# A change to a kernel

A Trainium2 kernel in raw Bass. Each change is traced through the code before it is run; then its result is given, and at the end why.

## The inputs

From the reference program:

~~~python
D_MODEL = 1024
BATCH = 1
SEQ = 256
DEPTH = 2
HEAD_DIM = 64
N_BRANCH = 4
BRANCH_WIDTH = D_MODEL // N_BRANCH
N_META = 16
BLOCK = 128
N_FRONT_PAD = BLOCK - N_META
SB_HEADS = BRANCH_WIDTH // HEAD_DIM
GLA_HEADS = BRANCH_WIDTH // HEAD_DIM
GLA_DK = HEAD_DIM // 2
GLA_DV = HEAD_DIM
GLA_LOW_RANK = 16
GLA_GATE_NORMALIZER = 16.0
ML_HEADS = BRANCH_WIDTH // HEAD_DIM
ML_DH = HEAD_DIM
CONV_WIDTH = 4
RET_HEADS = BRANCH_WIDTH // HEAD_DIM
RET_DH = HEAD_DIM
D_FF = -(-8 * D_MODEL // (3 * 256)) * 256
ROPE_BASE = 10000.0
NORM_EPS = 1e-6
IN_SPLIT_SIZES = (
    BRANCH_WIDTH, BRANCH_WIDTH, BRANCH_WIDTH,
    GLA_HEADS * GLA_DK, GLA_HEADS * GLA_DK, GLA_HEADS * GLA_DV,
    GLA_HEADS * GLA_DV, GLA_LOW_RANK,
    2 * BRANCH_WIDTH, BRANCH_WIDTH, ML_HEADS, ML_HEADS, BRANCH_WIDTH,
    BRANCH_WIDTH, BRANCH_WIDTH, BRANCH_WIDTH, BRANCH_WIDTH,
    N_BRANCH * D_MODEL,
)
IN_WIDTH = sum(IN_SPLIT_SIZES)
kernel_name = "hybrid_sb_gla_mlstm_retnet_block"
def setup_inputs(seed: int = 0) -> dict:
    key = jax.random.key(seed)
    ks = jax.random.split(key, 24)
    def nrm(k, shape, scale):
        return jax.random.normal(k, shape, F32) * scale
    def gain(k, shape):
        return 1.0 + 0.02 * jax.random.normal(k, shape, F32)
    return {
        'x': nrm(ks[0], (BATCH, SEQ, D_MODEL), 1.0),
        'meta_tokens': nrm(ks[1], (N_META, D_MODEL), 1.0),
        'norm_mix_pre': gain(ks[2], (DEPTH, D_MODEL)),
        'norm_mix_post': gain(ks[3], (DEPTH, D_MODEL)),
        'norm_ffn_pre': gain(ks[4], (DEPTH, D_MODEL)),
        'norm_ffn_post': gain(ks[5], (DEPTH, D_MODEL)),
        'w_in': nrm(ks[6], (DEPTH, D_MODEL, IN_WIDTH), D_MODEL ** -0.5),
        'gla_w_gate_up': nrm(ks[7], (DEPTH, GLA_LOW_RANK, GLA_HEADS * GLA_DK), GLA_LOW_RANK ** -0.5),
        'gla_b_gate': nrm(ks[8], (DEPTH, GLA_HEADS * GLA_DK), 0.1),
        'gla_norm': gain(ks[9], (DEPTH, GLA_HEADS * GLA_DV)),
        'ml_conv': nrm(ks[10], (DEPTH, CONV_WIDTH, 2 * BRANCH_WIDTH), CONV_WIDTH ** -0.5),
        'ml_b_i': nrm(ks[11], (DEPTH, ML_HEADS), 0.1),
        'ml_b_f': jnp.linspace(3.0, 6.0, ML_HEADS, dtype=F32)[None, :] + nrm(ks[12], (DEPTH, ML_HEADS), 0.1),
        'ml_norm': gain(ks[13], (DEPTH, BRANCH_WIDTH)),
        'ret_norm': gain(ks[14], (DEPTH, BRANCH_WIDTH)),
        'w_branch': nrm(ks[15], (DEPTH, N_BRANCH, BRANCH_WIDTH, D_MODEL), BRANCH_WIDTH ** -0.5),
        'b_merge': nrm(ks[16], (DEPTH, N_BRANCH, D_MODEL), 0.1),
        'w_out': nrm(ks[17], (DEPTH, D_MODEL, D_MODEL), D_MODEL ** -0.5),
        'ffn_w_gate': nrm(ks[18], (DEPTH, D_MODEL, D_FF), D_MODEL ** -0.5),
        'ffn_w_up': nrm(ks[19], (DEPTH, D_MODEL, D_FF), D_MODEL ** -0.5),
        'ffn_w_down': nrm(ks[20], (DEPTH, D_FF, D_MODEL), D_FF ** -0.5),
    }
def setup_inputs(seed=0):
    import zlib
    import numpy as np
    out = dict(_drawn_inputs(seed))
    spreads = {}
    factors = {'norm_ffn_post': 2.962,
     'gla_norm': 16.744,
     'ml_b_i': 64.0,
     'ml_norm': 18.404,
     'ret_norm': 18.164}
    for name, (base, spread) in spreads.items():
        noise = np.random.default_rng([zlib.crc32(name.encode()), seed]).standard_normal(out[name].shape)
        drawn = base * np.exp(spread * noise) if base else spread * noise
        out[name] = __import__('jax').numpy.asarray(drawn.astype(out[name].dtype))
    for name, factor in factors.items():
        out[name] = (out[name] * factor).astype(out[name].dtype)
    return out
~~~

## The kernel

This version passes the check below. Parts that the changes do not touch are left out, as marked.

~~~python
from contextlib import ExitStack
import numpy as np
import concourse.bass as bass
from concourse import mybir
F32 = mybir.dt.float32
F32R = mybir.dt.float32r
ALU = mybir.AluOpType
ACT = mybir.ActivationFunctionType
ds = bass.ds
P = 128
D = 1024
KT = D // P
DEPTH = 2
# ... lines 14 to 17 left out
HD = 64
DFF = 2816
FT = DFF // P
# ... lines 21 to 33 left out
MIX = [("small", None, "small"), ("mqk0", C_MQK, "two"), ("mqk1", C_MQK + 256, "two"), ("gr", C_GR, "two"),
# ... lines 35 to 38 left out
MIX_NO = {name: n for n, (name, _, _) in enumerate(MIX)}
TILES_OF = {"small": 1, "two": 2, "v": 3}
# ... lines 41 to 44 left out
NLOGIT, NBRANCH, NOUT, NGU, NDOWN = 16, 4, 4, FT, 12
GROUPS = len(MIX) + NLOGIT + NBRANCH + NOUT + NGU + NDOWN
DOWN_K = (8, 8, 6)
CONSTS = [("ident", 128), ("mean", 128), ("eps", 1), ("negtri", 128), ("negones", 128), ("perm", 128), ("negtri0", 32),
# ... lines 49 to 54 left out
def constants():
# ... lines 56 to 58 left out
    c["mean"][:] = 1.0 / D
# ... lines 60 to 67 left out
    q0 = np.arange(T)[None, :]
# ... lines 69 to 77 left out
    half = HD // 2
    freq = (10000.0 ** (-np.arange(half, dtype=np.float32) / half)).astype(np.float32)
# ... lines 80 to 82 left out
    other = np.where(p % HD < half, p + half, p - half)
# ... lines 84 to 94 left out
PROJECT = [("group", "small"), ("group", "mqk0"), ("gate",), ("group", "mqk1"), ("silu_tables",), ("group", "gr"), ("conv", 0), ("group", "rg"),
# ... lines 96 to 134 left out
    5: [("values", 0, 0), ("gla_scores0",)],
    6: [("values", 0, 1), ("gla_scores", 0), ("gla_scores", 1)],
    7: [("gla_scores", 2), ("gla_scores", 3)],
    8: [("values", 1, 0)],
    9: [("values", 1, 1), ("ml_exponent0",), ("ml_scores0",), ("ml_exponent", 0), ("ml_scores", 0)],
    10: [("ml_exponent", 1), ("ml_scores", 1)],
    11: [("ml_exponent", 2), ("ml_scores", 2)],
    12: [("ml_exponent", 3), ("ml_scores", 3)],
    13: [("ml_den",)],
    14: [("values", 2, 0)],
    15: [("values", 2, 1), ("ret_scores0",), ("ret_scores", 0), ("ret_scores", 1)],
    16: [("ret_scores", 2), ("ret_scores", 3)],
    17: [("values", 3, 0)],
    18: [("values", 3, 1)],
    19: [("headsum",)],
    20: [("headbc", 0)],
    21: [("headbc", 1)],
    23: [("headbc", 2)],
    24: [("headbc", 3)],
    25: [("headbc", 4)],
    26: [("headbc", 5)],
# ... lines 156 to 162 stand in the diff
    def free(n):
        nonlocal done
        for _ in range(n):
            done += 1
            signal.append(("tile", done, 1))
    def last_of(used, before=0):
        nonlocal halves
        halves += before + used
        signal.append(("half", halves, used))
    free(KT + DEPTH)
    for _ in range(DEPTH):
        f = {}
        def stage(name):
            f[name] = len(signal)
        stage("norm0"), free(1)
        for step in STEPS:
            stage(step)
            if step[0] == "group":
                kind = KIND[step[1]]
                if kind == "two":
                    last_of(1), last_of(1)
# ... lines 184 to 186 left out
            elif step[0] == "logit":
                last_of(1)
            elif step[0] in ("gate", "rot", "headsum", "headbc"):
# ... lines 190 to 194 left out
        stage("gu"), [last_of(1) for _ in range(2 * NGU)]
# ... lines 196 to 199 left out
        first.append(f)
# ... lines 201 to 203 left out
    return first, signal, out_first
def build(nc, x, meta_tokens, norm_mix_pre, norm_mix_post, norm_ffn_pre, norm_ffn_post, w_in, gla_w_gate_up,
          gla_b_gate, gla_norm, ml_conv, ml_b_i, ml_b_f, ml_norm, ret_norm, w_branch, b_merge, w_out,
          ffn_w_gate, ffn_w_up, ffn_w_down, consts, out):
    TILE, SIGNAL, TILE_OUT = plan_tiles()
    with ExitStack() as ctx:
# ... lines 210 to 219 left out
        xh = sb("xh", [P, KT, T], F32R)
        xl = sb("xl", [P, KT, T], F32R)
# ... lines 222 to 254 left out
        mix_spec = [("sbq", [P, 2, T]), ("sbk", [P, 2, T]), ("rq", [P, 2, T]), ("rk", [P, 2, T]),
# ... lines 256 to 258 left out
                    ("small", [P, T]), ("gwork", [P, T]), ("cum", [P, T]), ("gwork2", [P, T]),
# ... lines 260 to 268 left out
        M.update(zip([n for n, _ in gla_spec], made))
# ... lines 270 to 272 left out
        (ah, al, silu_g, prod), end = tenants(b0, [("ah", [P, FT, T], F32R), ("al", [P, FT, T], F32R),
                                                   ("silu_g", [P, 2, T], F32), ("prod", [P, 2, T], F32)])
        assert end <= b0 + 4 * words
        (acc, half, term), end2 = tenants(e1 + 4 * 8 * T, [("acc", [P, 2, T], F32), ("half", [P, 2, T], F32),
# ... lines 277 to 281 left out
        banks = ctx.enter_context(nc.psum_tensor("banks", [P, 8, 512], F32))
# ... lines 283 to 296 left out
        names = """sq_summed silu_ready silu_scaled log_ready rstd_ready xn_ready xh_ready xl_ready post_scaled h_ready pad_set
# ... lines 298 to 301 left out
            branch_free half_ready merge_step mh_ready ml_ready ah_ready al_ready""".split()
        (sq_summed, silu_ready, silu_scaled, log_ready, rstd_ready, xn_ready, xh_ready, xl_ready, post_scaled, h_ready, pad_set,
# ... lines 304 to 307 left out
         branch_free, half_ready, merge_step, mh_ready, ml_ready, ah_ready, al_ready) = (per_layer(n) for n in names)
        G_MIX = [l * GROUPS for l in range(DEPTH)]
        G_LOGIT = [g + len(MIX) for g in G_MIX]
        G_BRANCH = [g + NLOGIT for g in G_LOGIT]
        G_OUT = [g + NBRANCH for g in G_BRANCH]
        G_GU = [g + NOUT for g in G_OUT]
        G_DOWN = [g + NGU for g in G_GU]
# ... lines 315 to 318 left out
        def wait_tile(eng, t, i=0, step=0):
            kind, n, _ = SIGNAL[t]
            per = SIGNAL[t + step][1] - n
            eng.wait_ge(tile_done if kind == "tile" else half_used, n + i * per)
        def wait_taken(eng, t, i=0, step=0):
            eng.wait_ge(bank_free[t % 2], t // 2 + 1 + i * (step // 2))
        def group_tile(l, name):
            return TILE[l][("group", name)]
# ... lines 327 to 330 left out
        def q_start(l):
            return META if l == DEPTH - 1 else 0
# ... lines 333 to 337 left out
        def _(sp):
            def load(g, src, i=0, step=0, nk=KT):
                if g >= 2:
                    sp.wait_ge(hi_ready, 2 * (g - 1) + i * (2 * step))
                    sp.wait_ge(lo_ready, 2 * (g - 1) + i * (2 * step))
# ... lines 343 to 349 left out
            for l in range(DEPTH):
                g = G_MIX[l]
                for name, c, kind in MIX:
                    if kind == "small":
# ... lines 354 to 365 left out
                with sp.Fori(0, NLOGIT // 2) as i:
                    for j in range(2):
                        load(G_LOGIT[l] + j, wm[:, :, ds(i * 512 + (C_MERGE + 256 * j), 256)], i, 2)
                with sp.Fori(0, NBRANCH // 2) as i:
                    for j in range(2):
                        load(G_BRANCH[l] + j, wb[:, :, ds(i * 512 + 256 * j, 256)], i, 2)
                with sp.Fori(0, NOUT // 2) as i:
                    for j in range(2):
                        load(G_OUT[l] + j, wo[:, :, ds(i * 512 + 256 * j, 256)], i, 2)
                with sp.Fori(0, NGU // 2) as i:
                    for j, w in enumerate((wg, wu)):
                        load(G_GU[l] + j, w[:, :, ds(i * 256, 256)], i, 2)
                with sp.Fori(0, 2) as i:
                    for j in range(6):
                        k = 8 * (j % 3)
                        nk = DOWN_K[j % 3]
                        load(G_DOWN[l] + j, wd[:, k:k + nk, ds(i * 512 + 256 * (j // 3), 256)], i, 6, nk)
            for n in range(4):
                half, b = n // 2, n % 2
                sp.wait_ge(out_rows, n + 1)
                sp.dma_start(out[0, b * P:(b + 1) * P, 512 * half:512 * half + 512],
                             otok[:, b, 512 * half:512 * half + 512]).then_inc(out_stored, 16)
            sp.wait_ge(out_stored, 64)
        @block.tensor
        def _(pe):
            mm = nc.tensor.matmul
            def open_tile(t, i=0, step=0):
                if t >= 2:
                    pe.wait_ge(bank_free[t % 2], t // 2 + i * (step // 2))
                return ring[t % 2]
            def close_tile(last, t):
                last.then_inc(tile_done if SIGNAL[t][0] == "tile" else half_used, SIGNAL[t][2])
            def use_half(g, c, i=0, step=0):
                pe.wait_ge(hi_ready, 2 * g + c + 1 + i * (2 * step))
                pe.wait_ge(lo_ready, 2 * g + c + 1 + i * (2 * step))
                return hi[g % 2], lo[g % 2]
            def product(dst, wh, wl, mh, ml, start, stop):
# ... lines 403 to 416 stand in the diff
                        mean(k)
                close_tile(last, t)
            def mean_square(l, n, q0):
                t = TILE[l][f"norm{n}"]
                ps = open_tile(t)
                def tile(k):
                    pe.wait_ge(sq_ready[l][n], k + 1)
                    last = mm(ps[:, 0:T - q0], cut["mean"], sq[:, k, q0:], start=k == 0, stop=k == KT - 1)
                    if k == KT - 1:
                        close_tile(last, t)
                if n == 2:
                    return tile
                if n == 0:
                    for k in range(KT):
                        tile(k)
                else:
                    pe.wait_ge(sq_summed[l], n // 2 * (KT - 2) + KT - 2)
                    tile(0)
                    tile(KT - 1)
            def group(l, name):
# ... lines 437 to 443 stand in the diff
                for b, tok in enumerate((0, KB1, KB2)):
                    ps = open_tile(t + b)
                    for k in range(KT):
                        last = product(ps[:, 0:256], xh[:, k, tok:tok + P], xl[:, k, tok:tok + P], wh[:, k, :], wl[:, k, :],
                                       k == 0, k == KT - 1)
                    close_tile(last, t + b)
            def gate(l):
                t = TILE[l][("gate",)]
                wait_taken(pe, group_tile(l, "small"))
                close_tile(mm(open_tile(t)[:, 0:T], wgate[:, l, :], M["small"][0:16, :], start=True, stop=True), t)
            def rot(l, i):
                name, t = ("rq", "rk")[i // 2], TILE[l][("rot", i)]
                wait_taken(pe, group_tile(l, name) + i % 2)
                close_tile(mm(open_tile(t)[:, 0:T], cut["perm"], M[name][:, i % 2, :], start=True, stop=True), t)
            def logit(l, j):
                features(TILE[l][("logit", j)], G_LOGIT[l] + j // 2, j % 2, xh, xl, q_start(l))
            def open_scores(l, mix, h):
                j = 4 * mix + h
                if j >= 2:
                    pe.wait_ge(sc_free[l], j - 1)
                return sc[j % 2]
# ... lines 465 to 565 left out
            def headsum(l):
                t = TILE[l][("headsum",)]
# ... lines 568 to 572 left out
            def headbc(l, p):
                t = TILE[l][("headbc", p)]
# ... lines 575 to 579 left out
                "sb_exponent": sb_exponent, "gla_scores0": gla_scores0, "gla_scores": gla_scores,
                "ml_exponent0": ml_exponent0, "ml_exponent": ml_exponent, "ml_scores0": ml_scores0,
                "ml_scores": lambda l, h: scores(l, ML, h, mq, mk), "ml_den": ml_den,
                "ret_scores0": ret_scores0, "ret_scores": lambda l, h: scores(l, RET, h, M["rq"], M["rk"]),
                "values": values,
            }
            def branch(l):
                q0 = q_start(l)
                for b in range(2):
                    wait_taken(pe, TILE[l][("logit", 2 * NLOGIT - 1)] - b)
                pe.wait_ge(yh_ready[l], 8)
                pe.wait_ge(yl_ready[l], 8)
                for m in range(KT):
                    wh, wl = use_half(G_BRANCH[l] + m // 2, m % 2)
                    if m >= 2:
                        pe.wait_ge(branch_free[l], m - 1)
                    c = m % 2 * P
                    for n in range(4):
                        for k in range(2):
                            last = product(branch_banks[m % 2][:, n, 0:T - q0], wh[:, 2 * n + k, c:c + P], wl[:, 2 * n + k, c:c + P],
                                           yh[:, 2 * n + k, q0:], yl[:, 2 * n + k, q0:], k == 0, k == 1)
# ... lines 601 to 627 stand in the diff
                        for c in range(2):
# ... lines 629 to 634 stand in the diff
                                               ah[:, kk, q0:], al[:, kk, q0:], kk == 0, kk == FT - 1)
                            if j % 3 == 2:
                                close_tile(last, tt)
                            else:
                                last.then_inc(half_used, 1)
            pe.wait_ge(first_loaded, 16)
            pe.wait_ge(meta_loaded, 16)
            for k in range(KT):
                pe.wait_ge(x_loaded[k // 4], 16)
                ps = open_tile(k)
                f = slice(k * P, k * P + P)
                nc.tensor.transpose(ps[:, 0:META], xt[0:META, 0, f], cut["ident"][0:META, 0:META])
                nc.tensor.transpose(ps[:, KB1:KB2], xt[:, 1, f], cut["ident"])
                close_tile(nc.tensor.transpose(ps[:, KB2:T], xt[:, 2, f], cut["ident"]), k)
            pe.wait_ge(par_loaded, 16 * 11)
            for l in range(DEPTH):
                t = KT + l
                close_tile(nc.tensor.transpose(open_tile(t)[:, 0:NPAR], prows[:, l, :], cut["ident"][0:NPAR, 0:NPAR]), t)
            for l in range(DEPTH):
                mean_square(l, 0, 0)
                if l == 0:
# ... lines 656 to 659 left out
                mean_square(l, 1, q_start(l))
                gate_up(l)
                down(l)
                mean_square(l, 3, q_start(l))
            for n, ps in enumerate((sc[0], sc[1], ex, k0)):
                half, b = n // 2, n % 2
                for c in range(4):
                    pe.wait_ge(h_ready[DEPTH - 1], KT + 4 * half + c + 1)
                    last = nc.tensor.transpose(ps[:, c * P:c * P + P], hT[:, 4 * half + c, META + b * P:META + b * P + P], cut["ident"])
                close_tile(last, TILE_OUT + n)
        @block.scalar
        def _(act):
            fn = nc.scalar.activation
            def round_half(n, i=0, step=0):
                if n >= 2 * G_END:
                    return
                g, c, k = n // 2, n % 2 * P, group_k(n // 2)
                act.wait_ge(raw_loaded[g % 2], 16 * (g // 2 + 1) + i * (4 * step))
                if g in G_MIX:
                    act.wait_ge(small_loaded, 32 * (G_MIX.index(g) + 1))
                if n >= 4:
                    act.wait_ge(half_used, n - 3 + i * step)
                fn(hi[g % 2][:, 0:k, c:c + P], raw[g % 2][:, 0:k, c:c + P], ACT.Copy).then_inc(hi_ready, 1)
# ... lines 683 to 685 left out
                if n == 2:
                    act.wait_ge(h_ready[l], k + 1)
                elif l:
                    act.wait_ge(h_ready[l - 1], KT + k + 1)
                else:
                    wait_taken(act, k)
                fn(sq[:, k, q0:], hT[:, k, q0:], ACT.Square).then_inc(sq_ready[l][n], 1)
            def root(l, n, q0):
                t = TILE[l][f"norm{n}"]
                wait_tile(act, t)
                taken(fn(rstd[:, q0:], ring[t % 2][:, 0:T - q0], ACT.Ln, bias=cut["eps"]), t)
                wait_taken(act, t)
                fn(rstd[:, q0:], rstd[:, q0:], ACT.Exp, scale=-0.5).then_inc(rstd_ready[l], 1)
            def round_x(l):
                for k in range(KT):
                    act.wait_ge(xn_ready[l], k + 1)
                    fn(xh[:, k, :], sq[:, k, :], ACT.Copy).then_inc(xh_ready[l], 1)
            def round_ffn_x(l, q0):
                for k in range(KT):
                    act.wait_ge(h_ready[l], k + 1)
                    fn(xh[:, k, q0:], hT[:, k, q0:], ACT.Copy, scale=par[:, l, R_FFNPRE + k:R_FFNPRE + k + 1]).then_inc(xh_ready[l], 1)
# ... lines 707 to 719 stand in the diff
                        ins = fn(M["small"][:], ps, ACT.Identity, bias=ifbias[:, l:l + 1])
                    elif name in ("mqk0", "mqk1"):
                        ins = fn(M["conv_in"][:, 2 * int(name[3]) + j, 3:], ps, ACT.Copy)
                    elif name == "gqk":
                        ins = fn((M["gq"], M["gk"])[j][:], ps, ACT.Copy, scale=(HD // 2) ** -0.5 if j == 0 else 1.0)
                    elif name in ("gr", "rg"):
                        ins = fn(M[name][:, j, :], ps, ACT.Silu)
                    elif name == "sbq":
                        ins = fn(M["sbq"][:, j, :], ps, ACT.Copy, scale=HD ** -0.5)
# ... lines 729 to 742 stand in the diff
                fn(M["mo"][:], M["mo"][:], ACT.Sigmoid).then_inc(mo_ready[l], 1)
            def gate_sigmoid(l, n):
                for j in (4 * n + 2, 4 * n + 3):
                    wait_taken(act, TILE[l][("logit", j)])
                v = gates[:, 4 * n:4 * n + 4, q_start(l):]
                fn(v, v, ACT.Sigmoid).then_inc(gates_ready[l], 1)
            def gate(l):
                t = TILE[l][("gate",)]
                wait_tile(act, t)
                taken(fn(M["gwork"][:], ring[t % 2][:, 0:T], ACT.Identity, bias=par[:, l, R_BGATE:R_BGATE + 1]), t)
            def conv_silu(l):
                for t in range(4):
                    act.wait_ge(conv_step[l], 12 + t + 1)
                    fn(M["mqk"][:, t, :], M["mqk"][:, t, :], ACT.Silu).then_inc(conv_done[l], 1)
            def softplus_part(dst, src, done, n, first_wait=None):
                if first_wait:
                    act.wait_ge(*first_wait)
                fn(dst, src, ACT.Abs).then_inc(done, 1)
                act.wait_ge(done, n + 1)
                fn(dst, dst, ACT.Exp, scale=-1.0).then_inc(done, 1)
                act.wait_ge(done, n + 2)
                fn(dst, dst, ACT.Ln, bias=1.0).then_inc(done, 1)
            def gla_soft_(l):
                softplus_part(M["gwork2"][:], M["gwork"][:], gla_soft[l], 0,
                              (bank_free[TILE[l][("gate",)] % 2], TILE[l][("gate",)] // 2 + 1))
            def ml_soft_(l):
                t = group_tile(l, "small")
                softplus_part(M["rows"][64:68, 0, :], M["small"][64:68, :], ml_soft[l], 0, (bank_free[t % 2], t // 2 + 1))
# ... lines 771 to 810 left out
            def head_rstd(l):
                r = M["rows"][0:12, 0, :]
                wait_taken(act, TILE[l][("headsum",)])
# ... lines 814 to 817 left out
                fn(yh[:, n, :], M["osb"][:, n, :], ACT.Copy).then_inc(yh_ready[l], 1)
            def y_plain(l):
                for n in range(2):
                    act.wait_ge(o_free[l], n + 1)
                    round_y(l, n)
            def y_rest(l, p):
                act.wait_ge(y_step[l], p + 1)
                round_y(l, NORM_ORDER[p])
            def tables(name):
                return lambda l: nc.scalar.preload_act_table_set(name)
            parts = {
                "group": group, "logit": logit, "gate_sigmoid": gate_sigmoid, "gate": gate, "conv_silu": conv_silu,
                "gla_soft": gla_soft_, "ml_soft": ml_soft_, "gla_exp": gla_exp_, "ml_em": ml_em_, "take_out": take_out,
                "sb_soft0": sb_soft0, "sb_soft": sb_soft_, "sb_p": sb_p_, "sb_p0": sb_p0_, "ml_w0": ml_w0, "ml_w": ml_w_,
                "den_abs": den_abs_, "head_square": head_square, "head_rstd": head_rstd, "mo_sigmoid": mo_sigmoid, "y_plain": y_plain, "y_rest": y_rest,
                "exp_tables": tables("natural_log_exp_and_others"), "silu_tables": tables("silu_and_others"),
                "sigmoid_tables": tables("sigmoid_and_others"),
            }
            def branch(l):
                q0 = q_start(l)
                def round_merged(m):
# ... lines 839 to 845 stand in the diff
            def take_sublayer(l, n, t, m, q0, i=0, step=0):
                wait_tile(act, t, i, step)
                k = ds(i * step + m, 1) if step else slice(m, m + 1)
                ps = ring[t % 2][:, 0:T - q0]
                fn(sq[:, k, q0:], ps, ACT.Square).then_inc(sq_ready[l][n], 1)
                taken(fn(sub[:, k, q0:], ps, ACT.Copy), t)
            def output(l):
# ... lines 853 to 880 stand in the diff
                           (R_MLN, ml_norm), (R_RETN, ret_norm)):
                n = src.shape[1] // P
                act.dma_start(prows[r:r + n, :, :], src.rearrange("l (a p) -> a l p", p=P)).then_inc(par_loaded, 16)
            act.dma_start(prows[R_CONV:R_CONV + 16, :, :], ml_conv.rearrange("l j (a p) -> (j a) l p", p=P)).then_inc(par_loaded, 16)
            act.dma_start(prows[R_BMERGE:NPAR, :, :], b_merge.rearrange("l n (a p) -> (n a) l p", p=P)).then_inc(par_loaded, 16)
            act.dma_start(wgate[:], gla_w_gate_up.rearrange("l r m -> r l m")).then_inc(par_loaded, 16)
            act.wait_ge(misc_set, 1)
            act.dma_start(ifbias[32:36, :], ml_b_i.rearrange("l h -> h l"), allow_slow_non_contiguous=True).then_inc(bias_loaded, 16)
            act.dma_start(ifbias[64:68, :], ml_b_f.rearrange("l h -> h l"), allow_slow_non_contiguous=True).then_inc(bias_loaded, 16)
            act.wait_ge(first_loaded, 16)
            exp_tables = tables("natural_log_exp_and_others")
            for l in range(DEPTH):
                q0 = q_start(l)
                if l == 0:
                    exp_tables(l)
                for k in range(KT):
                    square_h(l, 0, k, 0)
                if l == 0:
                    round_half(0)
                    act.dma_start(const[:, CONST_FIRST:], consts[:, CONST_FIRST:]).then_inc(const_loaded, 16)
# ... lines 901 to 907 stand in the diff
                exp_tables(l)
                output(l)
                root(l, 1, q0)
                round_ffn_x(l, q0)
                root(l, 2, q0)
                tables("silu_and_others")(l)
                gate_up(l)
                exp_tables(l)
                down(l)
                root(l, 3, q0)
            for n, ps in enumerate((sc[0], sc[1], ex, k0)):
                half, b = n // 2, n % 2
                wait_tile(act, TILE_OUT + n)
                fn(otok[:, b, 512 * half:512 * half + 512], ps, ACT.Copy).then_inc(out_rows, 1)
        @block.vector
        def _(dve):
            tt, ts, stt = nc.vector.tensor_tensor, nc.vector.tensor_scalar, nc.vector.scalar_tensor_tensor
            scan = nc.vector.tensor_tensor_scan
            def rest_of_half(n, i=0, step=0):
                if n >= 2 * G_END:
                    return
                g, c, k = n // 2, n % 2 * P, group_k(n // 2)
                dve.wait_ge(hi_ready, n + 1 + i * step)
                tt(lo[g % 2][:, 0:k, c:c + P], raw[g % 2][:, 0:k, c:c + P], hi[g % 2][:, 0:k, c:c + P].bitcast(F32), ALU.subtract).then_inc(lo_ready, 1)
            def taken(ins, t):
                ins.then_inc(bank_free[t % 2], 1)
            def pre_norm(l):
                dve.wait_ge(rstd_ready[l], 1)
                for k in range(KT):
                    stt(sq[:, k, :], hT[:, k, :], par[:, l, R_MIXPRE + k:R_MIXPRE + k + 1], rstd[:], ALU.mult, ALU.mult).then_inc(xn_ready[l], 1)
            def post_norm(l, n, q0, row, behind=None):
                dve.wait_ge(rstd_ready[l], n + 1)
                for k in range(KT):
                    stt(sub[:, k, q0:], sub[:, k, q0:], par[:, l, row + k:row + k + 1], rstd[:, q0:], ALU.mult, ALU.mult).then_inc(post_scaled[l], 1)
                    if behind and k >= 3:
                        behind(k - 3)
                if behind:
                    for k in range(KT - 3, KT):
                        behind(k)
            def rest_of_ffn_x(l, q0):
                def tile(k):
                    dve.wait_ge(xh_ready[l], KT + k + 1)
                    stt(xl[:, k, q0:], hT[:, k, q0:], par[:, l, R_FFNPRE + k:R_FFNPRE + k + 1], xh[:, k, q0:].bitcast(F32),
                        ALU.mult, ALU.subtract).then_inc(xl_ready[l], 1)
                return tile
            def group(l, name):
# ... lines 954 to 962 stand in the diff
                for h in range(HEADS):
                    ins = nc.vector.tensor_copy(M["v0"][quad_real[h], mix, :], ring[t % 2][0:META, h * HD:h * HD + HD])
                taken(ins, t)
# ... lines 966 to 974 stand in the diff
                turned = M["sa"][:, i % 2, 0:T]
                wait_tile(dve, t)
                taken(tt(turned, ring[t % 2][:, 0:T], cut["sin"], ALU.mult), t)
                tt(v, v, cut["cos"], ALU.mult).then_inc(rot_cos[l], 1)
                wait_taken(dve, t)
                dve.wait_ge(rot_cos[l], i + 1)
                tt(v, v, turned, ALU.add).then_inc(rot_done[l], 1)
            def conv(l, j):
                if j == 0:
                    for name in ("mqk0", "mqk1"):
                        for c in range(2):
                            wait_taken(dve, group_tile(l, name) + c)
                    dve.wait_ge(pad_set[l], 1)
                for t in range(4):
                    tap = par[:, l, R_CONV + 4 * j + t:R_CONV + 4 * j + t + 1]
                    src = M["conv_in"][:, t, j:j + T]
                    if j == 0:
                        ts(M["mqk"][:, t, :], src, tap, None, ALU.mult).then_inc(conv_step[l], 1)
                    else:
                        dve.wait_ge(conv_step[l], 4 * (j - 1) + t + 1)
# ... lines 995 to 1004 left out
            def ml_rows(l):
                rows, small = M["rows"], M["small"]
                dve.wait_ge(ml_soft[l], 3)
                stt(rows[64:68, 1, :], small[64:68, :], 0.0, rows[64:68, 0, :], ALU.min, ALU.subtract).then_inc(ml_dve[l], 1)
# ... lines 1009 to 1013 left out
                tt(rows[32:36, 1, :], small[32:36, :], rows[32:36, 0, :], ALU.subtract).then_inc(ml_dve[l], 1)
# ... lines 1015 to 1090 left out
            def head_var(l):
                t = TILE[l][("headsum",)]
# ... lines 1093 to 1101 left out
            def y_rest(l, p):
                osb, n, t = M["osb"], NORM_ORDER[p], TILE[l][("headbc", p)]
# ... lines 1104 to 1108 left out
                    dve.wait_ge(mo_ready[l], 1)
                tt(osb[:, n, :], osb[:, n, :], M[gate][:, n % 2, :], ALU.mult).then_inc(y_step[l], 1)
                rest_of_y(l, p + 2, n)
            parts = {
                "group": group, "logit": logit, "rot": rot, "conv": conv, "gla_log": gla_log, "gla_decay": gla_decay,
                "ml_rows": ml_rows, "sb_keep0": sb_keep0_, "sb_keep": sb_keep_head, "sb_mask": sb_mask, "sb_mask0": sb_mask0,
                "gla_p0": gla_p0, "gla_p": gla_p, "ml_mask0": ml_mask0, "ml_mask": ml_mask, "ml_p0": ml_p0, "ml_p": ml_p,
                "den_square": den_square, "ret_p0": ret_p0, "ret_p": ret_p, "head_var": head_var,
                "y_plain": y_plain, "y_rest": y_rest,
            }
            def branch(l):
                q0 = q_start(l)
                dve.wait_ge(gates_ready[l], SIGMOID_FROM // 4)
                for b in range(2):
                    wait_taken(dve, TILE[l][("logit", 2 * NLOGIT - 1 - b)])
                def rest_of_merged(m):
                    dve.wait_ge(mh_ready[l], m + 1)
                    tt(xl[:, m, q0:], acc[:, m % 2, q0:], xh[:, m, q0:].bitcast(F32), ALU.subtract).then_inc(ml_ready[l], 1)
                by_branch = gates[:].rearrange("p (n m) t -> p n m t", n=4)
                for m in range(KT):
                    dve.wait_ge(half_used, 2 * G_BRANCH[l] + m + 1)
# ... lines 1130 to 1163 stand in the diff
            nc.vector.memset(gl[:], 0.0).then_inc(misc_set, 1)
            nc.vector.memset(gr_rows[:], 0.0).then_inc(misc_set, 1)
            dve.wait_ge(misc_set, 5)
            nc.vector.memset(gl[32:36, :], 1.0).then_inc(misc_set, 1)
            dve.wait_ge(first_loaded, 16)
            for h in range(HEADS):
                ts(gr_rows[0:4, h, :], ones[0:4, :], cut["ident"][0:4, h:h + 1], None, ALU.mult).then_inc(misc_set, 1)
            for k in range(KT):
                wait_tile(dve, k)
                taken(nc.vector.tensor_copy(hT[:, k, :], ring[k % 2][:, 0:T]), k)
            for l in range(DEPTH):
                t = KT + l
                wait_tile(dve, t)
                taken(nc.vector.tensor_copy(par[:, l, :], ring[t % 2][:, 0:NPAR]), t)
            for l in range(DEPTH):
                wait_taken(dve, KT + l)
            rest_of_half(0)
            for l in range(DEPTH):
# ... lines 1182 to 1188 stand in the diff
                output(l)
                post_norm(l, 1, q0, R_MIXPOST, rest_of_ffn_x(l, q0))
                gate_up(l)
                down(l)
                post_norm(l, 3, q0, R_FFNPOST)
        @block.gpsimd
        def _(pool):
            tt = nc.gpsimd.tensor_tensor
            def rest_of_x(l):
                for k in range(KT):
                    pool.wait_ge(xh_ready[l], k + 1)
                    tt(xl[:, k, :], sq[:, k, :], xh[:, k, :].bitcast(F32), ALU.subtract).then_inc(xl_ready[l], 1)
            def sum_squares(l, n, q0):
                for k in range(1, KT - 1):
                    pool.wait_ge(sq_ready[l][n], k + 1)
                    if k > 1:
                        pool.wait_ge(sq_summed[l], n // 2 * (KT - 2) + k - 1)
                    elif n == 3:
                        pool.wait_ge(sq_summed[l], KT - 2)
                    tt(sq[:, 0, q0:], sq[:, 0, q0:], sq[:, k, q0:], ALU.add).then_inc(sq_summed[l], 1)
            def scale_silu(l, q0):
# ... lines 1210 to 1214 left out
            def merge(l):
                q0 = q_start(l)
                for m in range(KT):
                    pool.wait_ge(branch_free[l], m + 1)
                    if m:
                        pool.wait_ge(merge_step[l], m)
                    tt(half[:, :, q0:], term[:, m % 2, 0:2, q0:], term[:, m % 2, 2:4, q0:], ALU.add).then_inc(half_ready[l], 1)
                    pool.wait_ge(half_ready[l], m + 1)
                    if m >= 2:
                        pool.wait_ge(ml_ready[l], m - 1)
                    tt(acc[:, m % 2, q0:], half[:, 0, q0:], half[:, 1, q0:], ALU.add).then_inc(merge_step[l], 1)
# ... lines 1226 to 1229 left out
            for l in range(DEPTH):
                q0 = q_start(l)
# ... lines 1232 to 1252 left out
~~~

## The check

Each version is built for the chip and then run in the instruction-level simulator with its race detector on. The run must end, and the outputs must be finite and agree with the reference within bounds. A version can fail by a data race, a semaphore race, a deadlock, NaN or inf, wrong values, a read of memory that it has not written, or a refusal by the build. The simulator fills memory that was never written with NaN and refuses most reads of bytes that still belong to an earlier tile.

## Change 1, to the kernel above

~~~diff
--- before.py
+++ after.py
@@ -156,7 +156,8 @@
 }
 STEPS = PROJECT + [step for j in range(2 * NLOGIT) for step in BEFORE.get(j, []) + [("logit", j)] + BEHIND.get(j, [])]
 SIGMOID_FROM = 20
-AHEAD = 2
+ROUND_AHEAD = 4
+REST_AHEAD = 3
 def plan_tiles():
     first, signal = [], []
     done = halves = 0
@@ -403,14 +404,14 @@
                 mm(dst, wh, mh, start=start, stop=False)
                 mm(dst, wh, ml, start=False, stop=False)
                 return mm(dst, wl, mh, start=False, stop=stop)
-            def features(t, g, c, mh, ml, q0, i=0, step=0, x_count=None, mean=None):
+            def features(t, g, c, mh, ml, q0, i=0, step=0, ready=None, mean=None):
                 wh, wl = use_half(g, c, i, step)
                 ps = open_tile(t, i, 2 * step)
                 f = slice(c * P, c * P + P)
                 for k in range(KT):
-                    if x_count:
-                        pe.wait_ge(xh_ready[x_count[0]], x_count[1] + k + 1)
-                        pe.wait_ge(xl_ready[x_count[0]], x_count[1] + k + 1)
+                    if ready:
+                        pe.wait_ge(ready[0], ready[2] + k + 1)
+                        pe.wait_ge(ready[1], ready[2] + k + 1)
                     last = product(ps[:, 0:T - q0], wh[:, k, f], wl[:, k, f], mh[:, k, q0:], ml[:, k, q0:],
                                    k == 0, k == KT - 1)
                     if mean:
@@ -437,7 +438,7 @@
                 g, t, kind = G_MIX[l] + MIX_NO[name], group_tile(l, name), KIND[name]
                 if kind != "v":
                     for j in range(TILES_OF[kind]):
-                        features(t + j, g, j, xh, xl, 0, x_count=(l, 0) if name == "small" else None)
+                        features(t + j, g, j, xh, xl, 0, ready=(xh_ready[l], xl_ready[l], 0) if name == "small" else None)
                     return
                 use_half(g, 0)
                 wh, wl = use_half(g, 1)
@@ -601,27 +602,23 @@
                     last.then_inc(half_used, 1)
             def output(l):
                 q0, g, t = q_start(l), G_OUT[l], TILE[l]["out"]
-                pe.wait_ge(mh_ready[l], KT)
-                pe.wait_ge(ml_ready[l], KT)
                 with pe.Fori(0, NOUT // 2) as i:
                     for j in range(2):
                         for c in range(2):
-                            features(t + 2 * j + c, g + j, c, xh, xl, q0, i, 2)
+                            features(t + 2 * j + c, g + j, c, xh, xl, q0, i, 2, (mh_ready[l], ml_ready[l], 0) if j + c == 0 else None)
             def gate_up(l):
                 q0, g, t = q_start(l), G_GU[l], TILE[l]["gu"]
                 mean = mean_square(l, 2, q0)
                 for j in range(2):
                     for c in range(2):
                         first = (j, c) == (0, 0)
-                        features(t + 2 * j + c, g + j, c, xh, xl, q0, x_count=(l, KT) if first else None, mean=mean if first else None)
+                        features(t + 2 * j + c, g + j, c, xh, xl, q0, ready=(xh_ready[l], xl_ready[l], KT) if first else None, mean=mean if first else None)
                 with pe.Fori(0, NGU // 2 - 1) as i:
                     for j in range(2, 4):
                         for c in range(2):
                             features(t + 2 * j + c, g + j, c, xh, xl, q0, i, 2)
             def down(l):
                 q0, g, t = q_start(l), G_DOWN[l], TILE[l]["down"]
-                pe.wait_ge(ah_ready[l], FT)
-                pe.wait_ge(al_ready[l], FT)
                 with pe.Fori(0, 2) as i:
                     for j in range(6):
                         n = DOWN_K[j % 3]
@@ -629,6 +626,9 @@
                             wh, wl = use_half(g + j, c, i, 6)
                             tt = t + 2 * (j // 3) + c
                             ps = open_tile(tt, i, 4) if j % 3 == 0 else ring[tt % 2]
+                            if j < 3 and c == 0:
+                                pe.wait_ge(ah_ready[l], 8 * j + n)
+                                pe.wait_ge(al_ready[l], 8 * j + n)
                             for k in range(n):
                                 kk = 8 * (j % 3) + k
                                 last = product(ps[:, 0:T - q0], wh[:, k, c * P:c * P + P], wl[:, k, c * P:c * P + P],
@@ -707,13 +707,12 @@
                     square_h(l, 2, k, q0)
             def group(l, name):
                 kind, t = KIND[name], group_tile(l, name)
-                half = 2 * (G_MIX[l] + MIX_NO[name]) + AHEAD
+                half = 2 * (G_MIX[l] + MIX_NO[name]) + ROUND_AHEAD
                 if kind == "v":
                     round_half(half)
                     round_half(half + 1)
                     return
                 for j in range(TILES_OF[kind]):
-                    round_half(half + j)
                     wait_tile(act, t + j)
                     ps = ring[(t + j) % 2][:, 0:T]
                     if name == "small":
@@ -729,14 +728,15 @@
                     else:
                         ins = fn(M[name][:, j, :], ps, ACT.Copy)
                     taken(ins, t + j)
+                    round_half(half + j)
                 if kind == "small":
                     round_half(half + 1)
             def logit(l, j):
                 q0, t = q_start(l), TILE[l][("logit", j)]
-                round_half(2 * G_LOGIT[l] + j + AHEAD)
                 wait_tile(act, t)
                 taken(fn(gates[:, j, q0:], ring[t % 2][:, 0:T - q0], ACT.Sigmoid if j >= SIGMOID_FROM else ACT.Identity,
                          bias=par[:, l, R_BMERGE + j:R_BMERGE + j + 1]), t)
+                round_half(2 * G_LOGIT[l] + j + ROUND_AHEAD)
             def mo_sigmoid(l):
                 for j in range(2):
                     wait_taken(act, group_tile(l, "mo") + j)
@@ -839,7 +839,7 @@
                     act.wait_ge(merge_step[l], m + 1)
                     fn(xh[:, m, q0:], acc[:, m % 2, q0:], ACT.Copy).then_inc(mh_ready[l], 1)
                 for m in range(KT):
-                    round_half(2 * G_BRANCH[l] + m + AHEAD)
+                    round_half(2 * G_BRANCH[l] + m + ROUND_AHEAD)
                     if m:
                         round_merged(m - 1)
                 round_merged(KT - 1)
@@ -853,28 +853,28 @@
                 q0, t = q_start(l), TILE[l]["out"]
                 with act.Fori(0, KT // 4) as i:
                     for m in range(4):
-                        round_half(2 * G_OUT[l] + m + AHEAD, i, 4)
                         take_sublayer(l, 1, t + m, m, q0, i, 4)
+                        round_half(2 * G_OUT[l] + m + ROUND_AHEAD, i, 4)
             def gate_up(l):
-                q0, n, t = q_start(l), 2 * G_GU[l] + AHEAD, TILE[l]["gu"]
+                q0, n, t = q_start(l), 2 * G_GU[l] + ROUND_AHEAD, TILE[l]["gu"]
                 with act.Fori(0, NGU // 2) as i:
                     for c in range(2):
-                        round_half(n + c, i, 4)
                         wait_taken(act, t + c, i, 4)
                         v = silu_g[:, c, q0:]
                         fn(v, v, ACT.Silu).then_inc(silu_ready[l], 1)
+                        round_half(n + c, i, 4)
                     for c in range(2):
-                        round_half(n + 2 + c, i, 4)
                         wait_taken(act, t + 2 + c, i, 4)
                         fn(ah[:, ds(i * 2 + c, 1), q0:], prod[:, c, q0:], ACT.Copy).then_inc(ah_ready[l], 1)
+                        round_half(n + 2 + c, i, 4)
             def down(l):
                 q0, g, t = q_start(l), G_DOWN[l], TILE[l]["down"]
                 for j in range(NDOWN):
                     for c in range(2):
-                        round_half(2 * (g + j) + c + AHEAD)
                         if j % 3 == 2:
                             m = 2 * (j // 3) + c
                             take_sublayer(l, 3, t + m, m, q0)
+                        round_half(2 * (g + j) + c + ROUND_AHEAD)
             act.dma_start(const[:, 0:CONST_FIRST], consts[:, 0:CONST_FIRST]).then_inc(first_loaded, 16)
             for r, src in ((R_MIXPRE, norm_mix_pre), (R_MIXPOST, norm_mix_post), (R_FFNPRE, norm_ffn_pre),
                            (R_FFNPOST, norm_ffn_post), (R_BGATE, gla_b_gate), (R_GLAN, gla_norm),
@@ -901,7 +901,8 @@
                 root(l, 0, 0)
                 round_x(l)
                 if l == 0:
-                    round_half(1)
+                    for n in range(1, ROUND_AHEAD):
+                        round_half(n)
                     act.wait_ge(bias_loaded, 32)
                 run_steps(l, parts)
                 branch(l)
@@ -954,9 +955,9 @@
                 g, t, kind = G_MIX[l] + MIX_NO[name], group_tile(l, name), KIND[name]
                 if name == "small":
                     nc.vector.memset(M["conv_in"][:, :, 0:3], 0.0).then_inc(pad_set[l], 1)
-                rest_of_half(2 * g + AHEAD)
+                rest_of_half(2 * g + REST_AHEAD)
                 if kind != "v":
-                    rest_of_half(2 * g + AHEAD + 1)
+                    rest_of_half(2 * g + REST_AHEAD + 1)
                     return
                 mix = V_OF[name]
                 wait_tile(dve, t)
@@ -966,9 +967,9 @@
                 for b in range(2):
                     wait_tile(dve, t + 1 + b)
                     taken(nc.vector.tensor_copy(M["v"][:, b, mix, :], ring[(t + 1 + b) % 2][:, 0:256]), t + 1 + b)
-                rest_of_half(2 * g + AHEAD + 1)
+                rest_of_half(2 * g + REST_AHEAD + 1)
             def logit(l, j):
-                rest_of_half(2 * G_LOGIT[l] + j + AHEAD)
+                rest_of_half(2 * G_LOGIT[l] + j + REST_AHEAD)
             def rot(l, i):
                 name, t = ("rq", "rk")[i // 2], TILE[l][("rot", i)]
                 v = M[name][:, i % 2, :]
@@ -1130,34 +1131,33 @@
                     if m >= 2:
                         dve.wait_ge(merge_step[l], m - 1)
                     tt(term[:, m % 2, :, q0:], branch_banks[m % 2][:, :, 0:T - q0], by_branch[:, :, m, q0:], ALU.mult).then_inc(branch_free[l], 1)
-                    rest_of_half(2 * G_BRANCH[l] + m + AHEAD)
+                    rest_of_half(2 * G_BRANCH[l] + m + REST_AHEAD)
                     if m:
                         rest_of_merged(m - 1)
                 rest_of_merged(KT - 1)
             def output(l):
                 with dve.Fori(0, KT // 4) as i:
                     for m in range(4):
-                        rest_of_half(2 * G_OUT[l] + m + AHEAD, i, 4)
+                        rest_of_half(2 * G_OUT[l] + m + REST_AHEAD, i, 4)
             def gate_up(l):
-                q0, n, t = q_start(l), 2 * G_GU[l] + AHEAD, TILE[l]["gu"]
+                q0, n, t = q_start(l), 2 * G_GU[l] + REST_AHEAD, TILE[l]["gu"]
                 dve.wait_ge(rstd_ready[l], 3)
                 with dve.Fori(0, NGU // 2) as i:
                     for c in range(2):
-                        rest_of_half(n + c, i, 4)
                         wait_tile(dve, t + c, i, 4)
                         dve.wait_ge(bank_free[(t + c) % 2], (t + c) // 2 + i * 2)
                         taken(tt(silu_g[:, c, q0:], ring[(t + c) % 2][:, 0:T - q0], rstd[:, q0:], ALU.mult), t + c)
+                        rest_of_half(n + c, i, 4)
                     for c in range(2):
-                        rest_of_half(n + 2 + c, i, 4)
                         wait_tile(dve, t + 2 + c, i, 4)
                         dve.wait_ge(silu_scaled[l], c + 1 + i * 2)
                         taken(tt(prod[:, c, q0:], ring[(t + c) % 2][:, 0:T - q0], silu_g[:, c, q0:], ALU.mult), t + 2 + c)
-                    for c in range(2):
+                        rest_of_half(n + 2 + c, i, 4)
                         dve.wait_ge(ah_ready[l], c + 1 + i * 2)
                         tt(al[:, ds(i * 2 + c, 1), q0:], prod[:, c:c + 1, q0:], ah[:, ds(i * 2 + c, 1), q0:].bitcast(F32), ALU.subtract).then_inc(al_ready[l], 1)
             def down(l):
                 for j in range(2 * NDOWN):
-                    rest_of_half(2 * G_DOWN[l] + j + AHEAD)
+                    rest_of_half(2 * G_DOWN[l] + j + REST_AHEAD)
             nc.vector.memset(ifbias[:], 0.0).then_inc(misc_set, 1)
             nc.vector.memset(ones[:], 1.0).then_inc(misc_set, 1)
             nc.vector.memset(dm2[:], 1.0).then_inc(misc_set, 1)
@@ -1182,7 +1182,8 @@
                 q0 = q_start(l)
                 pre_norm(l)
                 if l == 0:
-                    rest_of_half(1)
+                    for n in range(1, REST_AHEAD):
+                        rest_of_half(n)
                     dve.wait_ge(const_loaded, 16)
                 run_steps(l, parts)
                 branch(l)
~~~

### Trace

1. Hunks in order.
 - `AHEAD = 2` becomes `ROUND_AHEAD = 4` (ACT, `hi`) and `REST_AHEAD = 3` (DVE, `lo`).
 - `features`: the pair `x_count` becomes a triple `ready` of two semaphores and a base.
 - PE `group`: passes the triple for "small".
 - PE `output`: `mh_ready >= KT` and `ml_ready >= KT` are removed from the top; the first tile waits per k instead. Touches the ring banks, `xh`, `xl`.
 - PE `gate_up`: triple form.
 - PE `down`: `ah_ready/al_ready >= FT` at the top become waits per K chunk.
 - ACT `group`, `logit`, `branch`, `output`, `gate_up`, `down`: `round_half` mostly moves behind the tile's evacuation; the index is +4.
 - ACT prologue: rounds halves 1 to 3.
 - DVE `group`, `logit`, `branch`, `output`, `gate_up`, `down`: index +3; in `gate_up` the `al` subtraction joins the second c loop.
 - DVE prologue: rests 1 and 2.

2. Weight slots. Half n lives in `hi[g % 2]` columns `c:c+P`, so its slot repeats every 4 halves. `act.wait_ge(half_used, n - 3 + i * step)` for half n+4 asks for n+1 used halves, that is, half n itself. Half 4 waits for 1, half 7 for 4. `lo` is written after `dve.wait_ge(hi_ready, n + 1 + i * step)`, so it inherits that guard. The raw slot guard `sp.wait_ge(hi_ready, 2 * (g - 1) ...)` with its `lo_ready` twin is count based and unchanged. No overwrite here.

3. Continuity of the indices. ACT prologue gives 0, 1, 2, 3; "small" (g=0) gives 4, 5; mqk0 gives 6, 7. The last mix group gives logit halves 2 and 3, logit j gives j+4, and j=31 gives branch half 3. DVE gives 0, 1, 2, then 3, 4, then 5, 6, and logit j gives j+3. Branch gives 4 to 11 on ACT, 3 to 10 on DVE, and output goes on from there. Each half occurs once.

4. Does a loop cross to a group with another k? ACT `gate_up` at i=10 reaches halves 4+40 to 4+43 = 44 to 47, which are down groups 0 and 1, both `DOWN_K` 8. DVE reaches 46. The 6-deep group is only reached in the unrolled `down`. Output crosses to gate groups with k = 8. Closed.

5. Deadlock in `gate_up`? DVE step h takes tile h, then wants half h+3, which ACT rounds at step h-1 after tile h-1 is taken. The merged loop waits `ah_ready` c+1 only after its own `taken`, and ACT writes `ah` after that taken. For a v group, DVE's last rest needs ACT half 2g+4, which waits for use of the v group; its third tile needs tile t taken, which DVE has already done. The lines that define v's signals are left out, but the counts fit. No cycle is seen.

6. `down`. At j=0, 1, 2 with c=0 the waits are 8, 16, 22: `8 * j + n`. Those cover kk 0..7, 8..15, 16..21 for both c of that j, and j=3..5 follow on the PE queue. At i=1 the waits are already met. The ring tile is guarded by `open_tile`. Closed.

7. `output`: operand order. At j+c=0 the k loop waits `mh_ready >= k+1` and `ml_ready >= k+1`, so the reads of `xh[:, k]` and `xl[:, k]` are ordered with `round_merged(k)` and `rest_of_merged(k)`. Later tiles come after that on PE. Operands close.

8. Did the removed waits guard anything else? `branch` writes `branch_banks[m % 2][:, n, 0:T - q0]` for n = 0..3 and two parities: 8 regions. T is 16 + 256 = 272 in layer 0 (q0 = 0), over 256 fp32, so two regions cannot share a bank of 512 fp32, and one matmul output stays in one bank. The Trainium skill's PSUM page gives 8 banks per partition, and `banks` is `[P, 8, 512]`. Eight separate regions therefore fill all of PSUM, the two ring banks included, although the line defining `branch_banks` is left out. The code agrees: `branch` begins with `wait_taken(pe, TILE[l][("logit", 2 * NLOGIT - 1)] - b)` for both ring tiles.

9. So what keeps output's first matmul away from a branch bank that DVE has not yet read? PE writes m=7 after `pe.wait_ge(branch_free[l], m - 1)`, that is 6: terms 0 to 5 read. After m=7 PE goes to `output`; the function `branch` ends with `last.then_inc(half_used, 1)` and no wait. Terms 6 and 7 may be pending.

10. Waits before the first matmul of `output` in layer 0.
 - `use_half(g, 0)`: hi_ready and lo_ready >= 2*G_OUT+1. Half 2*G_OUT is branch half 8. ACT rounds it at m=4 (4+4), DVE makes its rest at m=5 (5+3). DVE issues that before term 6.
 - `open_tile(t)`: `bank_free[t % 2]` at `t // 2`, counting ring tiles only; DVE's reads of the branch products signal `branch_free`, not `bank_free`. The last ring tiles are logits 30 and 31, long taken.
 - k=0: `mh_ready >= 1`, `ml_ready >= 1`. `rest_of_merged(0)` runs in DVE trip m=1, so this holds after term 1.
 None of these follows term 6 or term 7.

11. Which banks meet? `mm(dst, wh, mh, start=start, ...)` with start at k=0 writes `ring[t % 2]`. If that bank belongs to parity 0, it holds the product of m=6, read by `tt(term[:, m % 2, :, q0:], branch_banks[m % 2]...)` at m=6. If it belongs to parity 1, it holds m=7, which PE has just written and DVE reads only after `half_used` counts m=7. Either way the write and the read have no order. The later waits at k=6 and k=7 (`ml_ready` 7 and 8) come after the k=0 write and cannot protect it.

12. Before the change, `ml_ready >= KT` needed `rest_of_merged(7)`, which follows term 7 on DVE and, through `mh_ready` and `merge_step`, waits for Pool's work on that term. That covered every branch read. The removed wait was the only such guard on PE, so PE may overwrite the product or meet DVE in the same bank and quadrant; the PSUM page lists the latter as a collision that hardware does not arbitrate.

13. Remaining place, the branch itself. ACT m rounds half m+4 after half m is used, DVE m wants half m+3 from ACT trip m-1, and Pool's merge waits on `ml_ready` m-1. Each points backward, so there is no cycle that would stop the run before output.

14. Forecast. Slots, counts and queues hold, and nothing in the build looks refused. The fault is the unordered write of output's first tile into a PSUM bank whose branch product for m=6 or m=7 DVE still has to read. The missing order is independent of timing, so the race detector should report it before wrong values are compared.

Verdict before the run: it fails with a data race (chance of passing: 6 in 100).

### Result

The version failed with a data race.

~~~text
PsumBankConflict: PSUM bank conflict (core 0): PE WRITE(banks) and the earlier DVE READ(banks) both use PSUM bank 0, partitions 0-31, and nothing orders them: the earlier instruction is DVE instruction #245 and engine PE is only synchronized with DVE instructions through #243.
Prior Instruction I-8974 : DVE TensorTensor wait:S[merge_step_l0]>=5 out=[dt.float32@term_91_set:[[2176, 128], [1, 1088]]] in=[dt.float32@banks_set:[[4096, 128], [512, 4], [1, 272]], dt.float32@gates_49_set+1632:[[8704, 128], [2176, 4], [1, 272]]] op=AluOpType.mult  update:S[branch_free_l0]++1
Current Instruction I-2932 :  PE Matmult wait:S[ml_ready_l0]>=1 out=[dt.float32@banks_set:[[4096, 128], [1, 272]]] in=[dt.float32r@xh_set:[[2176, 128], [1, 272]], dt.float32r@hi1_set:[[2048, 128], [1, 128]]] start_tensor_calc=True stop_tensor_calc=False tile_size=(128, 128) tile_position=(0, 0) 
~~~

## Trying a fix

Step 11 found this. DVE #245 waits for `merge_step` 5, so m=6; the PE write waits for `ml_ready` 1, so k=0 of `output`. PE is ordered only through #243. Waiting for `branch_free` KT orders terms 6 and 7 while keeping the per-k waits.

~~~diff
--- before.py
+++ after.py
@@ -603,4 +603,5 @@
             def output(l):
                 q0, g, t = q_start(l), G_OUT[l], TILE[l]["out"]
+                pe.wait_ge(branch_free[l], KT)
                 with pe.Fori(0, NOUT // 2) as i:
                     for j in range(2):
~~~

`branch_free` is raised once per term on DVE, so KT puts all eight bank reads before PE's first `output` write. Term 7 needs only PE's finished branch products, `merge_step` 6 and rests up to branch half 9, whose ACT rounding waits for half 5; no cycle follows. In `down`, `open_tile` already guards the ring, so no twin is needed there. The remaining risk is a fault in left-out lines that this one hid. Chance of passing: 85 in 100.

The patched version passed the check.

The pass confirms that the k=0 write lacked order behind DVE's read of the m=6 product; no chip run was made. The patch cures the fault. Where output's first tile stands in bank 0, as the message shows for layer 0, it adds more order than needed: there term 6 suffices, a count of `KT - 1`, and tile 0's k=7 wait for `ml_ready` 8 holds the later tiles behind term 7. There it gives up the overlap of tile 0's early k with term 7. The lines that place the other ring bank and number layer 1's tiles are left out, so the printed code does not show that `KT - 1` would do in both layers.

The try's list of what term 7 needs is not complete. `rest_of_merged(5)` stands before term 7 on DVE and waits for `mh_ready` 6, which ACT raises after it rounds branch half 10. That rounding waits for the use of branch half 6, which PE finishes before `output`, so there is still no cycle.

## Why change 1 failed

The rule that decides the case is the PSUM page's, in the Trainium skill: two engines on one bank and quadrant need an order, whichever columns they touch. Before the change each full count gave it: `ml_ready` through `rest_of_merged(7)` on DVE, `mh_ready` through `merge_step` and Pool's `branch_free` wait.

On a chip, the page says, such a collision raises an error and returns wrong data.

The trace in hindsight. Steps 9 to 12 decided the case. Steps 9 to 11 hold, and so does step 12 except where it calls the removed `ml_ready` wait the only such guard on PE: the removed `mh_ready` wait gave the order too. Step 11 left the parity open; the message settles it as the m=6 read. Step 8 inferred from left-out lines that ring and branch banks overlap; the message confirms it for bank 0. Step 5 rested partly on left-out signals of the v groups; the patched version's pass agrees with it. No second fault was reported.

To carry over. When a full-count wait is split into per-k waits, list what else the full count ordered, such as reads of PSUM banks that the next phase reuses, and check that each new access that meets one of them, from the first on, is still ordered behind it, by its per-k count or by another wait.
